# A change to a kernel

A Trainium2 kernel in Tile. Each change is traced through the code before it is run; then its result is given, and at the end why.

## The inputs

From the reference program:

~~~python
D_MODEL = 2048
BATCH = 1
SEQ = 512
DEPTH = 2
DEC_BATCH = 8
DEC_SEQ = 8
PAST_LEN = 4096
PAGE_SIZE = 128
D_MIX = D_MODEL
POOL_WIDTH = D_MIX // 2
POOL_WINDOWS = (2, 4, 8, 16)
POOL_GROUPS = len(POOL_WINDOWS)
POOL_GROUP_DIM = POOL_WIDTH // POOL_GROUPS
POOL_BUF = max(POOL_WINDOWS) - 1
RET_WIDTH = D_MIX - POOL_WIDTH
RET_HEADS = 4
RET_DK = RET_WIDTH // RET_HEADS
RET_DV = RET_WIDTH // RET_HEADS
RET_CHUNK = 128
ROPE_BASE = 10000.0
PLE_DIM = 256
EPS = 1e-6
SPLITS = (POOL_WIDTH, 2 * POOL_WIDTH, 2 * POOL_WIDTH + RET_HEADS * RET_DK,
          2 * POOL_WIDTH + 2 * RET_HEADS * RET_DK, 2 * POOL_WIDTH + 2 * RET_HEADS * RET_DK + RET_WIDTH)
IN_COLS = 2 * POOL_WIDTH + 2 * RET_HEADS * RET_DK + 2 * RET_WIDTH
kernel_name = "hybrid_pool_retention_decoder_step"
_drawn_inputs = setup_inputs
def setup_inputs(seed: int = 0) -> dict:
    key = jax.random.key(seed)
    ks = jax.random.split(key, 20)
    f32 = jnp.float32
    nrm = lambda k, shape, s: jax.random.normal(k, shape, f32) * s
    return {
        "x_prompt": nrm(ks[0], (BATCH, SEQ, D_MODEL), 1.0),
        "x_sample": nrm(ks[1], (DEC_BATCH, DEC_SEQ, D_MODEL), 1.0),
        "state_ret": nrm(ks[2], (DEPTH, DEC_BATCH, RET_HEADS, RET_DK, RET_DV), 0.5),
        "state_pool": nrm(ks[3], (DEPTH, DEC_BATCH, POOL_BUF, POOL_WIDTH), 1.0),
        "p_prompt": nrm(ks[4], (DEPTH, BATCH, SEQ, PLE_DIM), 1.0),
        "p_sample": nrm(ks[5], (DEPTH, DEC_BATCH, DEC_SEQ, PLE_DIM), 1.0),
        "w_in": nrm(ks[6], (DEPTH, D_MODEL, IN_COLS), D_MODEL ** -0.5),
        "w_pool": nrm(ks[7], (DEPTH, POOL_GROUPS, POOL_GROUP_DIM, POOL_GROUP_DIM), POOL_GROUP_DIM ** -0.5),
        "pool_scale": 1.0 + nrm(ks[8], (DEPTH, POOL_WIDTH), 0.02),
        "w_out": nrm(ks[9], (DEPTH, D_MIX, D_MODEL), D_MIX ** -0.5),
        "pre_g": 1.0 + nrm(ks[10], (DEPTH, D_MODEL), 0.02),
        "post_g": 1.0 + nrm(ks[11], (DEPTH, D_MODEL), 0.02),
        "w_ple": nrm(ks[12], (DEPTH, PLE_DIM, D_MODEL), PLE_DIM ** -0.5),
        "ple_g": 1.0 + nrm(ks[13], (DEPTH, D_MODEL), 0.02),
        "w_ple_gate": nrm(ks[14], (DEPTH, D_MODEL, D_MODEL), D_MODEL ** -0.5),
        "b_ple_gate": nrm(ks[15], (DEPTH, D_MODEL), 0.02),
    }
def setup_inputs(seed=0):
    import zlib
    import numpy as np
    out = dict(_drawn_inputs(seed))
    spreads = {}
    factors = {'pool_scale': 12.669, 'post_g': 7.836, 'ple_g': 15.225, 'b_ple_gate': 8.0}
    for name, (base, spread) in spreads.items():
        noise = np.random.default_rng([zlib.crc32(name.encode()), seed]).standard_normal(out[name].shape)
        drawn = base * np.exp(spread * noise) if base else spread * noise
        out[name] = __import__('jax').numpy.asarray(drawn.astype(out[name].dtype))
    for name, factor in factors.items():
        out[name] = (out[name] * factor).astype(out[name].dtype)
    return out
~~~

## The kernel

This version passes the check below.

~~~python
from contextlib import ExitStack
import concourse.bass as bass
import concourse.tile as tile
from concourse import mybir
from concourse._compat import with_exitstack
F32 = mybir.dt.float32
F32R = mybir.dt.float32r
I32 = mybir.dt.int32
AF = mybir.ActivationFunctionType
ALU = mybir.AluOpType
PSUM = bass.MemoryType.PSUM
P = 128
L = 2
KT = 16
NP = 512
NB = 8
NS = 8
NT = NP + NB * NS
HN = NT // 2
QN = NT // 4
NH = 4
DK = 256
WINDOWS = (2, 4, 8, 16)
BUF = 15
SEG = BUF + NS
EW = BUF + NP + NB * SEG
EPS = 1e-6
HB = 32
def half(ap, h):
    return ap[:, h * HN:(h + 1) * HN]
@with_exitstack
def decoder_kernel(ctx: ExitStack, tc: tile.TileContext, a, decay8):
    nc = tc.nc
    sb = ctx.enter_context(tc.tile_pool(name="sb", bufs=1))
    ps = ctx.enter_context(tc.tile_pool(name="ps", bufs=2, space=PSUM))
    BUFS = {"raw": 2, "wh": 5, "wl": 5, "S": 3, "long": 4, "tmp": 4, "d": 4, "part": 4, "x": 4, "u": 6, "g": 2, "smp": 2, "es": 2}
    def buf(tag, shape=(P, NT), dt=F32):
        return sb.tile(list(shape), dt, tag=tag, name=tag, bufs=BUFS.get(tag, 1))
    def slot(i, shape=(P, NT), dt=F32):
        return sb.tile(list(shape), dt, tag=f"m{i}", name=f"m{i}", bufs=1)
    class Ring:
        def __init__(self, first, n):
            self.first, self.n, self.i = first, n, 0
        def tile(self, shape=(P, NT), dt=F32):
            t = slot(self.first + self.i, shape, dt)
            self.i = (self.i + 1) % self.n
            return t
    def tmp():
        return buf("tmp")
    def load_const(name, shape):
        t = sb.tile(shape, F32, name="c_" + name)
        nc.sync.dma_start(out=t, in_=a[name])
        return t
    ones = sb.tile([P, 32], F32, name="ones")
    nc.vector.memset(ones, 1.0)
    pick = sb.tile([P, 4, P], F32, name="pick")
    nc.vector.memset(pick, 0.0)
    for q in range(4):
        nc.vector.memset(pick[32 * q:32 * q + 1, q], 1.0)
    own_rows = sb.tile([P, 4], F32, name="own_rows")
    nc.vector.memset(own_rows, 0.0)
    for r in range(4):
        nc.vector.memset(own_rows[32 * r:32 * r + 32, r:r + 1], 1.0)
    def dram(name, n=KT):
        return [tc.dram_tile([P, NT], F32, name=f"{name}{i}") for i in range(n)]
    x_dram, m_dram = dram("x"), [dram(f"m{l}") for l in range(L)]
    ple_dram = [dram(f"ple{l}") for l in range(L)]
    gate_dram = [dram(f"gate{l}") for l in range(L)]
    operand_dram = [[tc.dram_tile([P, NT], F32R, name=f"operand{l}_{i}") for i in range(28)] for l in range(L)]
    proj_dram = [dram(f"proj{l}", 48) for l in range(L)]
    def split(hi, lo, src, scale=None):
        if scale is None:
            nc.scalar.copy(hi, src)
            return nc.vector.tensor_tensor(out=lo, in0=src, in1=hi.bitcast(F32), op=ALU.subtract)
        else:
            nc.scalar.activation(hi, src, AF.Copy, scale=scale)
            return nc.vector.scalar_tensor_tensor(
                out=lo, in0=src, scalar=scale, in1=hi.bitcast(F32), op0=ALU.mult, op1=ALU.subtract
            )
    last_split = [None]
    def load_weights(src):
        raw = buf("raw", (P, 16, P))
        nc.sync.dma_start(out=raw, in_=src)
        return raw
    def split_part(src):
        hi = buf("wh", (P, 4, P), F32R)
        lo = buf("wl", (P, 4, P), F32R)
        last_split[0] = split(hi, lo, src)
        return hi, lo
    def split_weights(raw, first, n):
        parts = [split_part(raw[:, c:c + 4]) for c in range(first, first + n, 4)]
        return [(parts[k // 4][0][:, k % 4], parts[k // 4][1][:, k % 4]) for k in range(n)]
    def mm3(out, wh, wl, xh, xl, start, stop, **kw):
        nc.tensor.matmul(out, wh, xh, start=start, stop=False, **kw)
        nc.tensor.matmul(out, wh, xl, start=False, stop=False, **kw)
        nc.tensor.matmul(out, wl, xh, start=False, stop=stop, **kw)
    def acc_tile():
        return ps.tile([P, 512], F32, tag="acc", name="acc", bufs=4)
    def mix_tile():
        return ps.tile([P, 512], F32, tag="po", name="po", bufs=2)
    def bank(shape):
        return ps.tile(list(shape), F32, tag="pb", name="pb", bufs=2)
    def gemm(w, xs, new=acc_tile, by_half=False):
        acc = [new()[:, :HN] for _ in range(2)]
        n = len(w)
        for hs in ((0,), (1,)) if by_half else ((0, 1),):
            for i, ((wh, wl), (xh, xl)) in enumerate(zip(w, xs)):
                for passno, (u, v) in enumerate(((wh, xh), (wh, xl), (wl, xh))):
                    for h in hs:
                        nc.tensor.matmul(
                            acc[h], u, v[:, h * HN:(h + 1) * HN],
                            start=(i == 0 and passno == 0), stop=(i == n - 1 and passno == 2),
                        )
        return acc
    def operand_set():
        return {n: [] for n in ("b11", "b12", "t1", "t2", "t3", "t4", "b21", "b22", "src")}
    def order(ops):
        stack = ExitStack()
        for at in ("tail", "tail_act"):
            if at in ops:
                stack.enter_context(tc.issue_after(ops[at].ins))
        return stack
    def own_slots(j):
        return [(lambda dims, i=i: slot(i, dims, F32R)) for i in (j, 4 + 2 * j, 5 + 2 * j, 12 + 2 * j, 13 + 2 * j, 20 + 2 * j, 21 + 2 * j)]
    def early_slots(j):
        return [(lambda dims, i=i: slot(i, dims, F32R)) for i in (j, 16 + 2 * j, 17 + 2 * j, 12 + 2 * j, 13 + 2 * j, 20 + 2 * j, 21 + 2 * j)]
    def spare_slots(j):
        tags = 3 * ["part"] + 2 * ["g"] + ["mask", "long"] if j else ["part"] + 6 * ["u"]
        return [(lambda dims, tag=tag: buf(tag, dims, F32R)) for tag in tags]
    def blocks(xs, pairs=range(4), ops=None, slots=own_slots, plain=None, gain=lambda k: None):
        ops = operand_set() if ops is None else ops
        new, x1 = {}, {}
        for j in pairs:
            new[j] = iter(slots(j))
            with order(ops):
                x1[j] = xs(2 * j)
            o = next(new[j])((P, 2, HN))
            split(o[:, 0], o[:, 1], x1[j][:, :HN], gain(2 * j))
            ops["b11"].append((o[:, 0], o[:, 1]))
            if plain:
                o = buf(plain, (P, 2, HN), F32R)
                split(o[:, 0], o[:, 1], x1[j][:, HN:], gain(2 * j))
                ops["b12"].append((o[:, 0], o[:, 1]))
        for j in pairs:
            with order(ops):
                x2 = xs(2 * j + 1)
            hi, lo = next(new[j])((P, NT)), next(new[j])((P, NT))
            split(hi, lo, x2, gain(2 * j + 1))
            ops["b21"].append((hi[:, :HN], lo[:, :HN]))
            ops["b22"].append((hi[:, HN:], lo[:, HN:]))
            ops["src"].append((x1[j], x2, new[j]))
        return ops
    def block_sums(eng, x1, x2, t12, t34):
        b11, b12 = x1[:, :HN], x1[:, HN:]
        b21, b22 = x2[:, :HN], x2[:, HN:]
        eng.tensor_tensor(out=t12[:, :HN], in0=b12, in1=b11, op=ALU.subtract)
        eng.tensor_tensor(out=t12[:, HN:], in0=b22, in1=t12[:, :HN], op=ALU.subtract)
        eng.tensor_tensor(out=t34[:, :HN], in0=b22, in1=b12, op=ALU.subtract)
        return eng.tensor_tensor(out=t34[:, HN:], in0=b21, in1=t12[:, HN:], op=ALU.subtract)
    def sums_of_blocks(ops, pairs=range(4), tag="u", engines=None, sums=None):
        for j in pairs:
            x1, x2, new = ops["src"][j]
            eng = engines[j] if engines else nc.vector
            if sums:
                t12, t34 = sums(2 * j), sums(2 * j + 1)
            else:
                t12, t34 = (buf(tag) for _ in range(2))
                with order(ops):
                    last = block_sums(eng, x1, x2, t12, t34)
                if eng is nc.vector:
                    ops["tail"] = last
            for src, n1, n2 in ((t12, "t1", "t2"), (t34, "t3", "t4")):
                hi, lo = next(new)((P, NT)), next(new)((P, NT))
                split(hi, lo, src)
                ops[n1].append((hi[:, :HN], lo[:, :HN]))
                ops[n2].append((hi[:, HN:], lo[:, HN:]))
        return ops
    def operands(xs, pairs=range(4), ops=None, tag="u", slots=own_slots):
        ops = operand_set() if ops is None else ops
        for j in pairs:
            blocks(xs, [j], ops, slots)
            sums_of_blocks(ops, [j], tag)
        return ops
    def plain_unit(raw, ops, d0, d1):
        for d, quads in ((d0, (0, 1)), (d1, (2, 3))):
            acc = [acc_tile()[:, :HN] for _ in range(2)]
            for i, quad in enumerate(quads):
                wh, wl = split_part(raw[:, 4 * quad:4 * quad + 4])
                if quad == 1:
                    ops["tail"] = last_split[0]
                for j in range(4):
                    xs = [ops[n][j] for n in (("b11", "b12") if i == 0 else ("b21", "b22"))]
                    for passno in range(3):
                        w = wl if passno == 2 else wh
                        for h in range(2):
                            nc.tensor.matmul(
                                acc[h], w[:, j], xs[h][passno == 1],
                                start=(i == 0 and j == 0 and passno == 0), stop=(i == 1 and j == 3 and passno == 2),
                            )
            for h in range(2):
                ops["tail_act"] = nc.scalar.copy(half(d, h), acc[h])
            yield
    def unit(raw, ops, d0, d1, first, eng):
        a11, a12, a21, a22 = (raw[:, 4 * i:4 * i + 4] for i in range(4))
        def combine(x, y, op, eng):
            s = buf("S", (P, 4, P))
            eng.tensor_tensor(out=s, in0=x, in1=y, op=op)
            return s
        def product(out, w, xs, start):
            wh, wl = split_part(w)
            for j, (xh, xl) in enumerate(xs):
                mm3(out, wh[:, j], wl[:, j], xh, xl, start and j == 0, j == 3, skip_group_check=True)
        def put(dst, src):
            if first:
                ops["tail_act"] = nc.scalar.copy(dst, src)
            else:
                nc.vector.tensor_tensor(out=dst, in0=dst, in1=src, op=ALU.add)
        def add(dst, src):
            return nc.vector.tensor_tensor(out=dst, in0=dst, in1=src, op=ALU.add)
        p, q = acc_tile()[:, :HN], acc_tile()[:, :HN]
        c11, c12, c21, c22 = d0[:, :HN], d0[:, HN:], d1[:, :HN], d1[:, HN:]
        s1 = combine(a21, a22, ALU.add, eng)
        product(p, a11, ops["b11"], True)
        put(c11, p)
        yield
        product(q, s1, ops["t1"], True)
        s2 = combine(s1, a11, ALU.subtract, nc.vector)
        s4 = combine(a12, s2, ALU.subtract, nc.vector)
        product(p, s2, ops["t2"], False)
        put(c12, p)
        s3 = combine(a11, a21, ALU.subtract, nc.vector)
        r = bank((P, HN))
        product(r, a12, ops["b21"], True)
        add(c11, r)
        product(p, s3, ops["t3"], False)
        put(c22, p)
        add(c22, q)
        yield
        product(p, a22, ops["t4"], False)
        put(c21, p)
        product(q, s4, ops["b22"], False)
        ops["tail"] = add(c12, q)
    def run_units(units):
        prev = None
        for u in units:
            next(u)
            if prev:
                next(prev, None)
            next(u)
            prev = u
        next(prev, None)
    def token_sums(sums, src, start, stop):
        for q in range(4):
            nc.tensor.matmul(sums[32 * q:32 * q + 32], ones, src[:, q * QN:(q + 1) * QN], start=start, stop=stop)
    def together(sums, srcs, start, stop):
        for i, src in enumerate(srcs):
            for q in range(4):
                mm = nc.tensor.matmul(
                    sums[32 * q:32 * q + 32], ones, src[:, q * QN:(q + 1) * QN],
                    start=start and i == 0, stop=stop and i == len(srcs) - 1,
                )
                if q == i == 0:
                    after_all(mm, [last_square[0]])
    def rsqrt(out, srcs, n, sums=None):
        if sums is None:
            sums = mix_tile()[:, :QN]
            for i, src in enumerate(srcs):
                token_sums(sums, src, i == 0, i == len(srcs) - 1)
        v, t, r = (w[:, i * QN:(i + 1) * QN] for w in (tmp(),) for i in range(3))
        nc.vector.tensor_scalar(v, sums, 1.0 / n, EPS, op0=ALU.mult, op1=ALU.add)
        nc.vector.tensor_scalar(r.bitcast(I32), v.bitcast(I32), 1, None, op0=ALU.logical_shift_right)
        nc.vector.tensor_scalar(r.bitcast(I32), r.bitcast(I32), -1.0, float(0x5F3759DF), op0=ALU.mult, op1=ALU.add)
        for _ in range(3):
            nc.vector.scalar_tensor_tensor(out=t, in0=r, scalar=-0.5, in1=r, op0=ALU.mult, op1=ALU.mult)
            nc.vector.tensor_tensor(out=t, in0=t, in1=v, op=ALU.mult)
            nc.vector.scalar_tensor_tensor(out=r, in0=t, scalar=1.5, in1=r, op0=ALU.add, op1=ALU.mult)
        for h in range(2):
            rows = mix_tile()[:, :HN]
            for q in (2 * h, 2 * h + 1):
                nc.tensor.matmul(rows[:, (q % 2) * QN:(q % 2 + 1) * QN], pick[:, q], r, start=True, stop=True)
            nc.scalar.copy(half(out, h), rows)
    last_square = [None]
    def after_all(ins, others):
        for other in others:
            tc.add_manual_dep(
                ins.ins, other.ins.name, mybir.DependencyInfo(mybir.DependencyClass.Sync, mybir.DependencyReason.DATA),
                reason="one burst",
            )
    def square(out, src):
        if isinstance(src, list):
            for h in range(2):
                last_square[0] = nc.scalar.activation(half(out, h), src[h], AF.Square)
        else:
            nc.scalar.activation(out, src, AF.Square)
    def square_into(acc, src, first):
        if first:
            square(acc, src)
        else:
            sq = tmp()
            square(sq, src)
            nc.vector.tensor_tensor(out=acc, in0=acc, in1=sq, op=ALU.add)
    warm = buf("mask", (P, 2, P))
    nc.gpsimd.memset(warm, 0.0)
    idle = bank((P, P))
    for _ in range(12):
        nc.tensor.matmul(idle, warm[:, 0], warm[:, 1], start=True, stop=True)
    vec = {"pre_g": sb.tile([P, L, KT], F32, name="c_pre_g")}
    nc.scalar.dma_start(out=vec["pre_g"], in_=a["pre_g"])
    consts = {}
    def load_tables():
        for n in ("post_g", "ple_g", "b_gate"):
            vec[n] = load_const(n, [P, L, KT])
        vec["pool_scale"] = load_const("pool_scale", [P, L, 8])
        consts["ident"] = load_const("ident", [P, P])
        consts["kdec"] = load_const("kdec", [P, NH, 4])
        consts["qdec_s"] = load_const("qdec_s", [P, NH, NS])
        consts["kdec_s"] = load_const("kdec_s", [P, NH, NS])
        consts["mask_s"] = load_const("mask_s", [P, NH, 64])
        consts["invcnt"] = load_const("invcnt", [P, 4, 16])
    def retention_state(l, h, s0_ring, qrep, kst, vst, po_s):
        for bg in range(2):
            s0s, loads = [], []
            for r in range(4):
                s0 = buf("x", (P, 2, DK)) if bg else s0_ring.tile((P, 2, DK))
                loads.append(nc.sync.dma_start(out=s0, in_=a["state_ret"][l, 4 * bg + r, h].rearrange("(t p) e -> p t e", p=P)))
                s0s.append(s0)
            for dt in range(2):
                for r in range(4):
                    b = 4 * bg + r
                    mm = nc.tensor.matmul(
                        po_s[32 * r:32 * r + 32, bg], qrep[:, dt, b * 32:b * 32 + 32], s0s[r][:, dt],
                        start=(dt == 0), stop=(dt == 1),
                    )
                    if dt == 0 and r == 0:
                        after_all(mm, loads)
            for r2 in range(2):
                kz = buf("u", (P, 2, DK), F32R)
                for i in range(2):
                    r = 2 * r2 + i
                    nc.scalar.activation(kz[:, i], kst[:, bg].bitcast(F32), AF.Copy, scale=own_rows[:, r:r + 1])
                for i in range(2):
                    r = 2 * r2 + i
                    s0 = s0s[r]
                    sp = bank((P, 2, DK))
                    for dt in range(2):
                        nc.tensor.matmul(sp[:, dt], kz[:, i, dt * P:(dt + 1) * P], vst[:, bg], start=True, stop=True)
                    nc.vector.scalar_tensor_tensor(out=s0, in0=s0, scalar=decay8[h], in1=sp, op0=ALU.mult, op1=ALU.add)
                    nc.sync.dma_start(out=a["new_ret_s"][l, 4 * bg + r, h].rearrange("(t p) e -> p t e", p=P), in_=s0)
    pairs = []
    for h in range(NH):
        pairs += [8 + h, 12 + h, 16 + h, 20 + h]
    groups = (3, 2, 1, 0)
    for g in groups:
        pairs += [g, 4 + g]
    def in_first(l, raws, ops):
        ss = buf("long") if l == 0 else stats["ss"]
        if l == 0:
            x, key = {}, ("in1", pairs[0])
            raws[key] = buf("raw", (P, 16, P))
            for quad, ks in enumerate(((0,), (2, 4, 6), (1,), (3, 5, 7))):
                if quad < 2:
                    cols = slice(4 * quad, 4 * quad + 4)
                    nc.sync.dma_start(out=raws[key][:, cols], in_=a["w_in1"][l, pairs[0], :, cols])
                for k in ks:
                    x[k] = buf("x" if len(x) < 4 else "part")
                    nc.sync.dma_start(out=x[k], in_=a["x"][:, k])
            nc.sync.dma_start(out=raws[key][:, 8:], in_=a["w_in1"][l, pairs[0], :, 8:])
        def gain(k):
            return vec["pre_g"][:, l, k:k + 1]
        FIRST = 8
        r2 = []
        def rest(k):
            if l == 0:
                t = buf("x")
                nc.sync.dma_start(out=t, in_=a["x"][:, k])
                square_into(ss, t, k == 0)
            t = buf("x")
            nc.sync.dma_start(out=t, in_=a["x"][:, k + 8] if l == 0 else x_dram[k + 8])
            if l == 0:
                square_into(ss, t, False)
            hi, lo = (slot(28 + 2 * k + i, (P, NT), F32R) for i in range(2))
            split(hi, lo, t, scale=vec["pre_g"][:, l, k + 8:k + 9])
            r2.append((hi, lo))
        def tables():
            rB = buf("long")
            rsqrt(rB, [ss], KT * P)
            cos, sin = buf("long"), buf("long")
            nc.sync.dma_start(out=cos, in_=a["cos"])
            nc.sync.dma_start(out=sin, in_=a["sin"])
            nc.vector.tensor_tensor(out=cos, in0=cos, in1=rB, op=ALU.mult)
            nc.vector.tensor_tensor(out=sin, in0=sin, in1=rB, op=ALU.mult)
            return r2, rB, cos, sin
        if ops is None:
            ops = blocks(lambda k: x[k], plain="tmp", gain=gain)
        out = []
        n_plain = 2 if l == 0 else 1
        keys = [("in1", p) for p in pairs] + [("in2", p) for p in pairs[:2]]
        def step(i, pr):
            fetch(l, raws, keys[i:i + 2])
            d = buf("d"), buf("d")
            if i < n_plain:
                yield from plain_unit(raws.pop(("in1", pr)), ops, d[0], d[1])
            else:
                if i == n_plain:
                    if l == 0:
                        for k in range(8):
                            nc.vector.tensor_scalar(x[k], x[k], gain(k), None, op0=ALU.mult)
                    sums_of_blocks(ops, range(2 * l, 4), engines=(nc.vector, nc.vector, nc.gpsimd, nc.gpsimd))
                yield from unit(raws.pop(("in1", pr)), ops, d[0], d[1], True, nc.vector if i >= 6 else nc.gpsimd)
            fetch(l, raws, keys[i + 2:i + 3])
            for c in range(2):
                nc.sync.dma_start(out=proj_dram[l][2 * pr + c], in_=d[c])
            if i == 3 and l == 0:
                load_tables()
            with order(ops):
                if FIRST <= i < FIRST + 8:
                    rest(i - FIRST)
                if i == FIRST + 8:
                    out.append(tables())
        run_units(step(i, pr) for i, pr in enumerate(pairs))
        return out[0]
    def fetch(l, raws, keys):
        for key in keys:
            if key not in raws:
                src = {"in1": "w_in1", "in2": "w_in2", "out": "w_out", "gate1": "w_gate1", "gate2": "w_gate2"}[key[0]]
                ap = a[src][l]
                for i in key[1:]:
                    ap = ap[i]
                raws[key] = load_weights(ap)
    def in_phase(l, raws, r2, rB, cos, sin):
        b_ring, st_ring, rot_ring, s0_ring = Ring(0, 12), Ring(12, 4), Ring(16, 8), Ring(24, 4)
        def columns(pr):
            keys = [("in2", p) for p in pairs] + [("out", 0, 0), ("out", 0, 1)]
            i = keys.index(("in2", pr))
            raw = raws.pop(("in2", pr))
            for c in range(2):
                t = buf("part")
                nc.sync.dma_start(out=t, in_=proj_dram[l][2 * pr + c])
                w = split_weights(raw, 8 * c, 8)
                if c == 1:
                    fetch(l, raws, keys[i + 1:i + 3])
                acc = gemm(w, r2)
                for h in range(2):
                    nc.vector.tensor_tensor(out=half(t, h), in0=acc[h], in1=half(t, h), op=ALU.add)
                yield t
        def rotary(pr):
            x = [rot_ring.tile() for _ in range(2)]
            u = [buf("d") for _ in range(2)]
            for i, t in enumerate(columns(pr)):
                nc.vector.tensor_tensor(out=x[i], in0=t, in1=cos, op=ALU.mult)
                nc.vector.tensor_tensor(out=u[i], in0=t, in1=sin, op=ALU.mult)
            nc.vector.tensor_tensor(out=x[0], in0=x[0], in1=u[1], op=ALU.subtract)
            nc.vector.tensor_tensor(out=x[1], in0=x[1], in1=u[0], op=ALU.add)
            return x
        def silu_gates(pr):
            for t in columns(pr):
                g = buf("g")
                nc.vector.tensor_tensor(out=g, in0=t, in1=rB, op=ALU.mult)
                nc.scalar.activation(g, g, AF.Silu)
                yield g
        def split_prompt(x):
            out = []
            for t in x:
                hi, lo = b_ring.tile((P, NP), F32R), b_ring.tile((P, NP), F32R)
                split(hi, lo, t[:, :NP])
                out.append((hi, lo))
            return out
        def by_batch(t):
            return t.rearrange("p d (b t) -> p (d b) t", t=NS)
        def sample_part(x, name, h):
            t = buf("smp", (P, 2, 64))
            for d in range(2):
                nc.vector.tensor_tensor(
                    out=t[:, d].rearrange("p (b t) -> p b t", t=NS), in0=x[d][:, NP:].rearrange("p (b t) -> p b t", t=NS),
                    in1=consts[name][:, h].unsqueeze(1).broadcast_to([P, NB, NS]), op=ALU.mult,
                )
            return t
        def sample_rows(t, hi_at):
            hi = buf("smph", (P, 2, 64), F32R)
            st = buf("u", (P, 2, 256))
            rep = st.rearrange("p d (b r t) -> p (d b) r t", r=4, t=NS)
            top, low = (slice(0, 2), slice(2, 4)) if hi_at == (0, 1) else (slice(0, 4, 2), slice(1, 4, 2))
            both = [P, 16, 2, NS]
            nc.scalar.copy(hi, t)
            hb = by_batch(hi.bitcast(F32)).unsqueeze(2).broadcast_to(both)
            nc.scalar.copy(rep[:, :, top], hb)
            nc.vector.tensor_tensor(out=rep[:, :, low], in0=by_batch(t).unsqueeze(2).broadcast_to(both), in1=hb, op=ALU.subtract)
            tp = bank((P, 2, DK))
            for bg in range(2):
                for dt in range(2):
                    nc.tensor.transpose(tp[:, bg, dt * P:(dt + 1) * P], st[:, dt, bg * P:(bg + 1) * P], consts["ident"])
            out = buf("u", (P, 2, DK), F32R)
            nc.scalar.copy(out, tp)
            return out
        def token_major(x, scale=None):
            out = []
            for j2 in range(2):
                tp = bank((P, 2, DK))
                for j in range(2):
                    for dt in range(2):
                        c = (2 * j2 + j) * P
                        nc.tensor.transpose(tp[:, j, dt * P:(dt + 1) * P], x[dt][:, c:c + P], consts["ident"])
                hi, lo = b_ring.tile((P, 2, DK), F32R), b_ring.tile((P, 2, DK), F32R)
                if scale is None:
                    split(hi, lo, tp)
                else:
                    for j in range(2):
                        jj = 2 * j2 + j
                        split(hi[:, j], lo[:, j], tp[:, j], scale=scale[:, jj:jj + 1])
                out += [(hi[:, j], lo[:, j]) for j in range(2)]
            return out
        def head(h):
            ident = consts["ident"]
            mask = buf("mask", (P, 640))
            nc.sync.dma_start(out=mask, in_=a["mask_p"][:, h])
            q = rotary(8 + h)
            qs = split_prompt(q)
            qd = sample_part(q, "qdec_s", h)
            qrep = buf("u", (P, 2, 256))
            nc.scalar.copy(
                qrep.rearrange("p d (b r t) -> p (d b) r t", r=4, t=NS),
                by_batch(qd).unsqueeze(2).broadcast_to([P, 16, 4, NS]),
            )
            k = rotary(12 + h)
            ks = split_prompt(k)
            kst = sample_rows(sample_part(k, "kdec_s", h), (0, 2))
            v = [rot_ring.tile() for _ in range(2)]
            for i, t in enumerate(columns(16 + h)):
                nc.vector.tensor_tensor(out=v[i], in0=t, in1=rB, op=ALU.mult)
            vt = token_major(v)
            vc = buf("smp", (P, 2, 64))
            for e in range(2):
                nc.scalar.copy(vc[:, e], v[e][:, NP:])
            vst = sample_rows(vc, (0, 1))
            tp = bank((P, 512))
            for dt in range(2):
                nc.tensor.transpose(tp[:, dt * P:(dt + 1) * P], v[dt][:, NT - P:], ident)
            vs = buf("vs", (P, DK))
            nc.scalar.copy(vs, tp[:, :DK])
            po = [mix_tile() for _ in range(2)]
            for j in range(4):
                c0 = min(j, 2) * P
                n = NP - c0
                sp = bank((P, 512))
                for dt in range(2):
                    mm3(sp[:, :n], ks[dt][0][:, j * P:(j + 1) * P], ks[dt][1][:, j * P:(j + 1) * P],
                        qs[dt][0][:, c0:], qs[dt][1][:, c0:], dt == 0, dt == 1)
                m0 = c0 - j * P + P
                sm = tmp()
                nc.vector.tensor_tensor(out=sm[:, :n], in0=sp[:, :n], in1=mask[:, m0:m0 + n], op=ALU.mult)
                sth, stl = st_ring.tile((P, NP), F32R), st_ring.tile((P, NP), F32R)
                split(sth[:, :n], stl[:, :n], sm[:, :n])
                for e in range(2):
                    mm3(po[e][:, c0:], vt[j][0][:, e * P:(e + 1) * P], vt[j][1][:, e * P:(e + 1) * P],
                        sth[:, :n], stl[:, :n], j == 0, j == 3)
            o = [rot_ring.tile() for _ in range(2)]
            for e in range(2):
                nc.scalar.copy(o[e][:, :NP], po[e])
            pss = bank((P, 512))
            for dt in range(2):
                nc.tensor.matmul(pss[:, :64], k[dt][:, NT - P:], q[dt][:, NP:], start=(dt == 0), stop=(dt == 1))
            sts = buf("sts", (P, 64))
            nc.vector.tensor_tensor(out=sts, in0=pss[:, :64], in1=consts["mask_s"][:, h], op=ALU.mult)
            pot = bank((P, 2, 64))
            for e in range(2):
                nc.tensor.matmul(pot[:, e], vs[:, e * P:(e + 1) * P], sts, start=True, stop=True)
            for e in range(2):
                nc.scalar.copy(o[e][:, NP:], pot[:, e])
            po_s = mix_tile().rearrange("p (g e) -> p g e", g=2)
            retention_state(l, h, s0_ring, qrep, kst, vst, po_s)
            osb = buf("u", (P, 2, DK))
            nc.scalar.copy(osb, po_s)
            pot = bank((P, 2, 2, P))
            for e in range(2):
                for bg in range(2):
                    nc.tensor.transpose(pot[:, e, bg], osb[:, bg, e * P:(e + 1) * P], ident)
            for e in range(2):
                os = o[e][:, NP:].rearrange("p (b t) -> p b t", t=NS)
                new = pot[:, e].rearrange("p g (b r t) -> p (g b) r t", r=4, t=NS)[:, :, 0]
                nc.vector.tensor_tensor(out=os, in0=os, in1=new, op=ALU.add)
            sq, sq2 = tmp(), tmp()
            nc.scalar.activation(sq, o[0], AF.Square)
            nc.scalar.activation(sq2, o[1], AF.Square)
            ro = tmp()
            rsqrt(ro, [sq, sq2], DK)
            for e in range(2):
                nc.vector.tensor_tensor(out=o[e], in0=o[e], in1=ro, op=ALU.mult)
            kt = token_major(k, scale=consts["kdec"][:, h])
            sf = bank((P, 2, DK))
            for dt in range(2):
                for j in range(4):
                    mm3(sf[:, dt], kt[j][0][:, dt * P:(dt + 1) * P], kt[j][1][:, dt * P:(dt + 1) * P],
                        vt[j][0], vt[j][1], j == 0, j == 3)
            so = s0_ring.tile((P, 2, DK))
            nc.scalar.copy(so, sf)
            nc.sync.dma_start(out=a["new_ret_p"][l, h].rearrange("(t p) e -> p t e", p=P), in_=so)
            for i, g in enumerate(silu_gates(20 + h)):
                nc.vector.tensor_tensor(out=o[i], in0=o[i], in1=g, op=ALU.mult)
            sums = [tmp() for _ in range(2)]
            block_sums(nc.vector, *o, *sums)
            both = buf("x", (P, 2, HN), F32R)
            split(both[:, 0], both[:, 1], o[0][:, :HN])
            nc.gpsimd.dma_start(out=operand_dram[l][7 * h], in_=both.rearrange("p a n -> p (a n)"))
            for i, src in enumerate([o[1]] + sums):
                parts = [buf("x", (P, NT), F32R) for _ in range(2)]
                split(*parts, src)
                for k, part in enumerate(parts):
                    nc.gpsimd.dma_start(out=operand_dram[l][7 * h + 1 + 2 * i + k], in_=part)
        def load_operands(j, ops):
            new = own_slots(j)
            tiles = []
            for i in range(7):
                t = new[i]((P, NT))
                nc.gpsimd.dma_start(out=t, in_=operand_dram[l][7 * j + i])
                tiles.append(t)
            ops["b11"].append((tiles[0][:, :HN], tiles[0][:, HN:]))
            for i, names in enumerate((("b21", "b22"), ("t1", "t2"), ("t3", "t4"))):
                hi, lo = tiles[1 + 2 * i:3 + 2 * i]
                for h, name in enumerate(names):
                    ops[name].append((half(hi, h), half(lo, h)))
        def pool_group(g):
            w = WINDOWS[g]
            npool = buf("np", (P, 2, 9, BUF))
            wraw = buf("u", (P, 2, DK))
            nc.sync.dma_start(out=wraw, in_=a["w_pool"][l, g])
            es = buf("u", (P, 2, 16 + NB * SEG))
            nc.vector.memset(es[:, :, :16], 0.0)
            nc.sync.dma_start(out=es[:, :, 16:], in_=a["state_pool"][l, :, 2 * g:2 * g + 2])
            wh, wl = buf("u", (P, 2, DK), F32R), buf("u", (P, 2, DK), F32R)
            split(wh, wl, wraw)
            xs = []
            for i, t in enumerate(columns(g)):
                e = buf("d", (P, 16 + NP))
                nc.vector.memset(e[:, :16], 0.0)
                nc.vector.tensor_tensor(out=e[:, 16:], in0=t[:, :NP], in1=rB[:, :NP], op=ALU.mult)
                seg = es[:, i, 16:].rearrange("p (b s) -> p b s", s=SEG)
                nc.vector.tensor_tensor(
                    out=seg[:, :, BUF:], in0=t[:, NP:].rearrange("p (b s) -> p b s", s=NS),
                    in1=rB[:, NP:].rearrange("p (b s) -> p b s", s=NS), op=ALU.mult,
                )
                nc.scalar.copy(npool[:, i, 0], e[:, NP + 1:])
                nc.scalar.copy(npool[:, i, 1:], seg[:, :, NS:])
                s, ss = tmp(), buf("es", (P, NB, SEG))
                for out, src, n in ((s[:, :NP], e, NP), (ss.rearrange("p b s -> p (b s)"), es[:, i], NB * SEG)):
                    nc.vector.tensor_tensor_scan(out, src[:, 16:], src[:, 16 - w:16 - w + n], 0.0, ALU.add, ALU.subtract)
                p = tmp()
                nc.vector.tensor_tensor(out=p[:, :16], in0=s[:, :16], in1=consts["invcnt"][:, g], op=ALU.mult)
                nc.vector.tensor_tensor(out=p[:, :16], in0=p[:, :16], in1=e[:, 16:32], op=ALU.subtract)
                nc.vector.scalar_tensor_tensor(
                    out=p[:, 16:NP], in0=s[:, 16:NP], scalar=1.0 / w, in1=e[:, 32:], op0=ALU.mult, op1=ALU.subtract
                )
                nc.vector.scalar_tensor_tensor(
                    out=p[:, NP:].rearrange("p (b s) -> p b s", s=NS), in0=ss[:, :, BUF:], scalar=1.0 / w,
                    in1=seg[:, :, BUF:], op0=ALU.mult, op1=ALU.subtract,
                )
                hi, lo = buf("u", (P, NT), F32R), buf("u", (P, NT), F32R)
                split(hi, lo, p)
                xs.append((hi, lo))
            nc.sync.dma_start(out=a["new_pool"][l, :, 2 * g:2 * g + 2], in_=npool)
            for c, gate in enumerate(silu_gates(4 + g)):
                acc = gemm([(wh[:, i, c * P:(c + 1) * P], wl[:, i, c * P:(c + 1) * P]) for i in range(2)], xs, mix_tile)
                kt = 2 * g + c
                y = buf("d")
                for i in range(2):
                    nc.vector.scalar_tensor_tensor(
                        out=half(y, i), in0=acc[i], scalar=vec["pool_scale"][:, l, kt:kt + 1], in1=half(gate, i),
                        op0=ALU.mult, op1=ALU.mult,
                    )
                nc.sync.dma_start(out=m_dram[l][kt], in_=y)
        for h in range(NH):
            head(h)
        out_ops = operand_set()
        for j, g in enumerate(groups):
            pool_group(g)
            load_operands(j, out_ops)
        return out_ops
    def loader(tiles):
        def xs(k):
            t = buf("x")
            nc.sync.dma_start(out=t, in_=tiles[k])
            return t
        return xs
    def out_phase(l, raws, ops_out):
        mo = [None] * KT
        ssm = buf("long")
        keys = [("out", g, p) for g in range(2) for p in range(8)]
        ops = {0: ops_out, 1: operand_set()}
        def out_step(n, g, p):
            cts = (2 * p, 2 * p + 1)
            fetch(l, raws, keys[n:n + 2])
            if g == 0:
                for ct in cts:
                    mo[ct] = slot(28 + ct)
            yield from unit(raws.pop(keys[n]), ops[g], mo[cts[0]], mo[cts[1]], g == 0, nc.gpsimd)
            fetch(l, raws, keys[n + 2:n + 3])
            if g == 0 and 1 <= p < 5:
                j = p - 1
                with order(ops[0]):
                    operands(loader(m_dram[l]), [j], ops[1], tag="d", slots=spare_slots if j < 2 else early_slots)
            if g:
                for ct in cts:
                    if ct < KT - 2:
                        square_into(ssm, mo[ct], ct == 0)
        run_units(out_step(n, *key[1:]) for n, key in enumerate(keys))
        rM = buf("long")
        last = [tmp() for _ in range(2)]
        for i, t in enumerate(last):
            square(t, mo[KT - 2 + i])
        rsqrt(rM, [ssm] + last, KT * P)
        pp = []
        for k in range(2):
            t = buf("x")
            nc.sync.dma_start(out=t, in_=a["p"][l, :, k])
            hi, lo = buf("d", (P, NT), F32R), buf("d", (P, NT), F32R)
            split(hi, lo, t)
            pp.append((hi, lo))
        sums = mix_tile()[:, :QN]
        squares = []
        for c8 in range(2):
            raw = load_weights(a["w_ple"][l, :, c8 * 8:(c8 + 1) * 8].rearrange("p c k n -> p (c k) n"))
            w = split_weights(raw, 0, 16)
            for c in range(8):
                ct = c8 * 8 + c
                acc = gemm(w[2 * c:2 * c + 2], pp)
                t, sq = buf("part"), buf(("tmp", "tmp", "tmp", "tmp", "g", "g", "u", "u")[ct % 8])
                for i in range(2):
                    nc.scalar.copy(half(t, i), acc[i])
                nc.gpsimd.dma_start(out=ple_dram[l][ct], in_=t)
                last_square[0] = nc.scalar.activation(sq, t, AF.Square)
                squares.append(sq)
                if len(squares) == 4:
                    together(sums, squares, ct == 3, ct == KT - 1)
                    squares = []
        def residual(first):
            def xs(k):
                kt = first + k
                m = mo[kt]
                xr = buf("x")
                nc.sync.dma_start(out=xr, in_=a["x"][:, kt] if l == 0 else x_dram[kt])
                nc.vector.scalar_tensor_tensor(
                    out=m, in0=m, scalar=vec["post_g"][:, l, kt:kt + 1], in1=rM, op0=ALU.mult, op1=ALU.mult
                )
                nc.vector.tensor_tensor(out=m, in0=m, in1=xr, op=ALU.add)
                return m
            return xs
        if l < L - 1:
            stats["ss"] = buf("long")
        rP = buf("long")
        def load_embedding(ct):
            pl = buf("x")
            nc.sync.dma_start(out=pl, in_=ple_dram[l][ct])
            return pl
        def gated(ct, t, acc, by_half):
            if ct + 2 < KT:
                pls.append(load_embedding(ct + 2))
            pl = pls[ct]
            nc.vector.scalar_tensor_tensor(
                out=pl, in0=pl, scalar=vec["ple_g"][:, l, ct:ct + 1], in1=rP, op0=ALU.mult, op1=ALU.mult
            )
            for hs in ((0,), (1,)) if by_half else ((0, 1),):
                cols = slice(hs[0] * HN, (hs[-1] + 1) * HN)
                for h in hs:
                    nc.vector.tensor_tensor(out=half(t, h), in0=acc[h], in1=half(t, h), op=ALU.add)
                gate, pc, mc = t[:, cols], pl[:, cols], mo[ct][:, cols]
                nc.scalar.activation(gate, gate, AF.Sigmoid, bias=vec["b_gate"][:, l, ct:ct + 1])
                nc.vector.tensor_tensor(out=pc, in0=pc, in1=gate, op=ALU.mult)
                nc.vector.tensor_tensor(out=mc, in0=mc, in1=pc, op=ALU.add)
                if l == L - 1:
                    nc.sync.dma_start(out=a["y"][:, ct, cols], in_=mc)
            if l < L - 1:
                nc.sync.dma_start(out=x_dram[ct], in_=mo[ct])
                square_into(stats["ss"], mo[ct], ct == 0)
        keys = [("gate1", p) for p in range(8)] + [("gate2", p) for p in range(8)]
        if l < L - 1:
            keys += [("in1", p) for p in pairs[:2]]
        def fetch_gate(n, m):
            for i in range(n, min(m, len(keys))):
                fetch(l if i < 16 else l + 1, raws, keys[i:i + 1])
        gate_ops = blocks(residual(0), plain="u")
        def gate_step(p):
            fetch_gate(p, p + 2)
            d = [buf("d") for _ in range(2)]
            if p < 2:
                yield from plain_unit(raws.pop(("gate1", p)), gate_ops, d[0], d[1])
            else:
                if p == 2:
                    sums_of_blocks(gate_ops, tag="tmp")
                yield from unit(raws.pop(("gate1", p)), gate_ops, d[0], d[1], True, nc.vector if p >= 4 else nc.gpsimd)
            fetch_gate(p + 2, p + 3)
            for c in range(2):
                nc.sync.dma_start(out=gate_dram[l][2 * p + c], in_=d[c])
            if p == 0:
                rsqrt(rP, None, KT * P, sums)
            if p < 4:
                hi, lo = (buf("u" if p < 3 else "g", (P, NT), F32R) for _ in range(2))
            else:
                hi, lo = (slot(m, (P, NT), F32R) for m in ((16, 17), (18, 19), (24, 25), (26, 27))[p - 4])
            with order(gate_ops):
                split(hi, lo, x2(p))
            g2.append((hi, lo))
        x2, g2 = residual(8), []
        run_units(gate_step(p) for p in range(8))
        def next_xs(k):
            nc.scalar.activation(mo[k], mo[k], AF.Copy, scale=vec["pre_g"][:, l + 1, k:k + 1])
            return mo[k]
        next_ops = operand_set() if l < L - 1 else None
        pls = [load_embedding(ct) for ct in range(2)]
        for p in range(8):
            raw = raws.pop(("gate2", p))
            for c in range(2):
                ct = 2 * p + c
                t = buf("part")
                nc.sync.dma_start(out=t, in_=gate_dram[l][ct])
                w = split_weights(raw, 8 * c, 8)
                if c == 1:
                    fetch_gate(p + 9, p + 11)
                by_half = l == L - 1 and ct == KT - 1
                gated(ct, t, gemm(w, g2, by_half=by_half), by_half)
            if l < L - 1 and p >= 4:
                blocks(next_xs, [p - 4], next_ops, plain="d")
                if 5 <= p < 7:
                    sums_of_blocks(next_ops, [p - 5], tag="x")
        return next_ops
    stats = {}
    raws = {}
    ops = None
    for l in range(L):
        state = in_first(l, raws, ops)
        ops = in_phase(l, raws, *state)
        ops = out_phase(l, raws, ops)
def _tables(np):
    f = np.float32
    half = DK // 2
    inv = (10000.0 ** (-(np.arange(half, dtype=f) / f(half))).astype(np.float64)).astype(f)
    pos = np.concatenate([np.arange(NP), 4096 + np.tile(np.arange(NS), NB)]).astype(f)
    ang = (inv[:, None] * pos[None, :]).astype(np.float64)
    lg = np.log(f(1.0) - f(2.0) ** (f(-5.0) - np.arange(NH, dtype=f))).astype(np.float64)
    sc = DK ** -0.5
    p = np.arange(P)
    d = (np.arange(640) - P)[None, :] - p[:, None]
    mask = np.where(d[:, None] >= 0, np.exp(np.maximum(d, 0)[:, None] * lg[None, :, None]) * sc, 0.0)
    tok = np.arange(64)
    t, b = tok % NS, tok // NS
    ds = t[None, :] - t[:, None]
    ok = (b[None, :] == b[:, None]) & (ds >= 0)
    mask_s = np.where(ok[:, None], np.exp(np.maximum(ds, 0)[:, None] * lg[None, :, None]) * sc, 0.0)
    kdec = np.exp((NP - 1 - (p[:, None, None] + P * np.arange(4)[None, None, :])) * lg[None, :, None]) * sc
    ones = np.ones((P, 1, 1))
    qdec_s = ones * np.exp((t[:NS] + 1)[None, :] * lg[:, None])[None]
    kdec_s = ones * (np.exp((NS - 1 - t[:NS])[None, :] * lg[:, None]) * sc)[None]
    w = np.array(WINDOWS)
    invcnt = ones * (1.0 / np.minimum(np.arange(16)[None, :] + 1, w[:, None]))[None]
    tables = {
        "cos": np.cos(ang), "sin": np.sin(ang), "ident": np.eye(P),
        "kdec": kdec, "qdec_s": qdec_s, "kdec_s": kdec_s,
        "mask_s": np.concatenate([np.zeros_like(mask_s), mask_s]), "mask_p": mask, "invcnt": invcnt,
    }
    return {k: np.ascontiguousarray(v.astype(f)) for k, v in tables.items()}, [float(np.exp(NS * g)) for g in lg]
def kernel(x_prompt, x_sample, state_ret, state_pool, p_prompt, p_sample, w_in, w_pool, pool_scale, w_out,
           pre_g, post_g, w_ple, ple_g, w_ple_gate, b_ple_gate):
    import numpy as np
    import concourse.bacc as bacc
    from concourse.bass_utils import run_bass_kernel_spmd
    def cols(w):
        l, k, c = w.shape
        return np.asarray(w).reshape(l, k // P, P, c // P, P).transpose(0, 3, 2, 1, 4)
    def strassen(w):
        l, k, c = w.shape
        w = np.asarray(w).reshape(l, k // (8 * P), 4, 2, P, c // (2 * P), 2, P)
        return w.transpose(0, 1, 5, 4, 6, 3, 2, 7).reshape(l, k // (8 * P), c // (2 * P), P, 16, P)
    def second_half(w):
        l, k, c = w.shape
        w = np.asarray(w).reshape(l, 2, 8, P, c // (2 * P), 2, P)[:, 1]
        return w.transpose(0, 3, 2, 4, 1, 5).reshape(l, c // (2 * P), P, 16, P)
    def per_channel(v):
        return np.asarray(v).reshape(L, -1, P).transpose(2, 0, 1)
    arrays, decay8 = _tables(np)
    x = np.concatenate([np.asarray(x_prompt).reshape(NP, -1), np.asarray(x_sample).reshape(NB * NS, -1)])
    p = np.concatenate([np.asarray(p_prompt).reshape(L, NP, -1), np.asarray(p_sample).reshape(L, NB * NS, -1)], axis=1)
    sp = np.asarray(state_pool).reshape(L, NB, BUF, 8, P).transpose(0, 4, 3, 1, 2)
    sp = np.concatenate([sp, np.zeros(sp.shape[:-1] + (NS,), sp.dtype)], axis=-1)
    arrays.update(
        x=x.T.reshape(KT, P, NT).transpose(1, 0, 2),
        p=p.transpose(0, 2, 1).reshape(L, 2, P, NT).transpose(0, 2, 1, 3),
        state_ret=np.asarray(state_ret),
        state_pool=sp.reshape(L, P, 8, NB * SEG),
        w_in1=strassen(w_in)[:, 0],
        w_in2=second_half(w_in),
        w_out=strassen(w_out)[:, ::-1], w_gate1=strassen(w_ple_gate)[:, 0], w_gate2=second_half(w_ple_gate),
        w_ple=cols(w_ple).transpose(0, 2, 1, 3, 4),
        w_pool=np.asarray(w_pool).reshape(L, 4, 2, P, DK).transpose(0, 1, 3, 2, 4),
        pre_g=per_channel(pre_g), post_g=per_channel(post_g), ple_g=per_channel(ple_g),
        b_gate=per_channel(b_ple_gate), pool_scale=per_channel(pool_scale),
    )
    arrays = {k: np.ascontiguousarray(v) for k, v in arrays.items()}
    outs = {
        "y": (P, KT, NT), "new_ret_p": (L, NH, DK, DK), "new_ret_s": (L, NB, NH, DK, DK), "new_pool": (L, P, 8, 9, BUF),
    }
    nc = bacc.Bacc("TRN2", target_bir_lowering=False, num_devices=1, dynamic_dma_scratch_size=1024)
    aps = {k: nc.dram_tensor("in_" + k, v.shape, mybir.dt.from_np(v.dtype), kind="ExternalInput").ap() for k, v in arrays.items()}
    aps.update({k: nc.dram_tensor("out_" + k, s, F32, kind="ExternalOutput").ap() for k, s in outs.items()})
    with tile.TileContext(nc, schedule_with_timeline_sim=True) as tc:
        decoder_kernel(tc, aps, decay8)
    r = run_bass_kernel_spmd(nc, [{"in_" + k: v for k, v in arrays.items()}], core_ids=[0]).results[0]
    y = np.asarray(r["out_y"]).transpose(2, 1, 0).reshape(NT, KT * P)
    pool = np.asarray(r["out_new_pool"]).transpose(0, 3, 4, 2, 1).reshape(L, 9, BUF, 8 * P)
    return (
        np.ascontiguousarray(y[:NP]).reshape(1, NP, KT * P),
        np.ascontiguousarray(y[NP:]).reshape(NB, NS, KT * P),
        np.asarray(r["out_new_ret_p"]).reshape(L, 1, NH, DK, DK),
        np.ascontiguousarray(pool[:, :1]),
        np.asarray(r["out_new_ret_s"]),
        np.ascontiguousarray(pool[:, 1:]),
    )
~~~

## The check

Each version is built for the chip and then run in the instruction-level simulator with its race detector on. The run must end, and the outputs must be finite and agree with the reference within bounds. A version can fail by a data race, a semaphore race, a deadlock, NaN or inf, wrong values, a read of memory that it has not written, or a refusal by the build. The simulator fills memory that was never written with NaN and refuses most reads of bytes that still belong to an earlier tile. Tile gives a tile its slot at its first write; tiles of one tag take their slots in the order in which the code first writes them, while other ready work may be reordered; a deadlock over slots is found when the kernel is built. The race detector takes semaphore waits and drains, with what follows from them, as order. Queue order serves between TensorE's matmuls and transposes, except in the row-tile case below; on another engine it does not order a compute instruction's write after an earlier compute instruction's read, whatever the distance. It also counts as data races, when nothing orders them, two engines on one PSUM bank and 32-partition quadrant, reads included; two matmuls from different row tiles of one tiling mode into one bank and quadrant; and two Pool instructions in which different Q7 cores both read or both write the same 16 partitions, the cores being counted from each operand's start partition. A wait on an engine's compute instruction covers its earlier compute instructions. Most reads of SBUF or PSUM bytes last written under another tensor's name are refused, padding included.

## Change 1, to the kernel above

~~~diff
--- before.py
+++ after.py
@@ -538,21 +538,45 @@
             vs = buf("vs", (P, DK))
             nc.scalar.copy(vs, tp[:, :DK])
             po = [mix_tile() for _ in range(2)]
+            n = 2 * P
             for j in range(4):
-                c0 = min(j, 2) * P
-                n = NP - c0
+                c0 = j // 2 * n
+                cols = slice(c0, c0 + n)
                 sp = bank((P, 512))
                 for dt in range(2):
                     mm3(sp[:, :n], ks[dt][0][:, j * P:(j + 1) * P], ks[dt][1][:, j * P:(j + 1) * P],
-                        qs[dt][0][:, c0:], qs[dt][1][:, c0:], dt == 0, dt == 1)
+                        qs[dt][0][:, cols], qs[dt][1][:, cols], dt == 0, dt == 1)
                 m0 = c0 - j * P + P
                 sm = tmp()
                 nc.vector.tensor_tensor(out=sm[:, :n], in0=sp[:, :n], in1=mask[:, m0:m0 + n], op=ALU.mult)
                 sth, stl = st_ring.tile((P, NP), F32R), st_ring.tile((P, NP), F32R)
                 split(sth[:, :n], stl[:, :n], sm[:, :n])
                 for e in range(2):
-                    mm3(po[e][:, c0:], vt[j][0][:, e * P:(e + 1) * P], vt[j][1][:, e * P:(e + 1) * P],
-                        sth[:, :n], stl[:, :n], j == 0, j == 3)
+                    mm3(po[e][:, cols], vt[j][0][:, e * P:(e + 1) * P], vt[j][1][:, e * P:(e + 1) * P],
+                        sth[:, :n], stl[:, :n], j % 2 == 0, j == 1, skip_group_check=True)
+            kt = token_major(k, scale=consts["kdec"][:, h])
+            def state_of(js):
+                sf = bank((P, 2, DK))
+                for dt in range(2):
+                    for j in js:
+                        mm3(sf[:, dt], kt[j][0][:, dt * P:(dt + 1) * P], kt[j][1][:, dt * P:(dt + 1) * P],
+                            vt[j][0], vt[j][1], j == js[0], j == js[-1])
+                return sf
+            so = s0_ring.tile((P, 2, DK))
+            nc.scalar.copy(so, state_of((0, 1)))
+            s1h, s1l = (st_ring.tile((P, 2, DK), F32R) for _ in range(2))
+            split(s1h, s1l, so)
+            qb = []
+            for dt in range(2):
+                t = tmp()[:, :n]
+                nc.vector.tensor_tensor(out=t, in0=q[dt][:, n:NP], in1=mask[:, 3 * P:], op=ALU.mult)
+                both = st_ring.tile((P, 2, n), F32R)
+                split(both[:, 0], both[:, 1], t)
+                qb.append((both[:, 0], both[:, 1]))
+            for e in range(2):
+                for dt in range(2):
+                    mm3(po[e][:, n:], s1h[:, dt, e * P:(e + 1) * P], s1l[:, dt, e * P:(e + 1) * P], *qb[dt],
+                        False, dt == 1, skip_group_check=True)
             o = [rot_ring.tile() for _ in range(2)]
             for e in range(2):
                 nc.scalar.copy(o[e][:, :NP], po[e])
@@ -585,14 +609,7 @@
             rsqrt(ro, [sq, sq2], DK)
             for e in range(2):
                 nc.vector.tensor_tensor(out=o[e], in0=o[e], in1=ro, op=ALU.mult)
-            kt = token_major(k, scale=consts["kdec"][:, h])
-            sf = bank((P, 2, DK))
-            for dt in range(2):
-                for j in range(4):
-                    mm3(sf[:, dt], kt[j][0][:, dt * P:(dt + 1) * P], kt[j][1][:, dt * P:(dt + 1) * P],
-                        vt[j][0], vt[j][1], j == 0, j == 3)
-            so = s0_ring.tile((P, 2, DK))
-            nc.scalar.copy(so, sf)
+            nc.vector.tensor_tensor(out=so, in0=so, in1=state_of((2, 3)), op=ALU.add)
             nc.sync.dma_start(out=a["new_ret_p"][l, h].rearrange("(t p) e -> p t e", p=P), in_=so)
             for i, g in enumerate(silu_gates(20 + h)):
                 nc.vector.tensor_tensor(out=o[i], in0=o[i], in1=g, op=ALU.mult)
@@ -839,6 +856,7 @@
     p = np.arange(P)
     d = (np.arange(640) - P)[None, :] - p[:, None]
     mask = np.where(d[:, None] >= 0, np.exp(np.maximum(d, 0)[:, None] * lg[None, :, None]) * sc, 0.0)
+    mask[:, :, 3 * P:] = np.exp((np.arange(2 * P, NP) - (NP - 1))[None, None, :] * lg[None, :, None])
     tok = np.arange(64)
     t, b = tok % NS, tok // NS
     ds = t[None, :] - t[:, None]
~~~

### Trace

1. The diff, hunk by hunk.
 - Score loop: `n` becomes 256, `c0 = j // 2 * n`, and `cols` replaces `c0:`. It touches `sp` (tag `pb`), `sm` (`tmp`), `sth`/`stl` (`st_ring`, m12–m15) and both `po` banks, with new start/stop flags.
 - After the loop: `kt` moves up (`b_ring`, m0–m11). `state_of` takes `pb` banks. `so` is taken from `s0_ring` (m24–m27). `s1h`, `s1l` and two `both` tiles come from `st_ring`, and two tiles from `tmp`. Cross-term matmuls go into `po[e][:, n:]`.
 - After the normalisation: the old `kt`, `sf`, `so` block goes, and `so` is added in place to `state_of((2, 3))`.
 - `_tables`: mask columns 384–639 are replaced by a query decay.

2. Mask indices. For j=0, c0=0 and m0=128, so columns 128–383 are read. For j=1, c0=0 and m0=0 (0–255). For j=2, c0=256 and m0=128. For j=3, m0=0. The score loop never reaches column 384, so the overwritten columns serve only `mask[:, 3 * P:]`, which is 256 wide. In `_tables` the right side has shape (1, 4, 256) and broadcasts into (128, 4, 256). This closes.

3. Mathematics of the cross term. `kdec` holds exp((511−k)·lg)·sc, and the new columns hold exp((q−511)·lg) for q from 256 to 511. The product is exp((q−k)·lg)·sc, the original weight for k < 256. The largest new factor, with head 0's lg ≈ −0.0317, is exp(8.1) ≈ 3300, which is harmless in fp32. `so[p, dt, e]` has d on the partitions, so `s1h[:, dt, e * P:(e + 1) * P]` as stationary operand gives output rows e and contracts d. Arguments to `mm3` line up: `*qb[dt]` fills xh and xl, then False and `dt == 1`. The values are right.

4. PSUM bits in `po[e]`. j=0 starts columns 0–255 and j=1 accumulates there. j=2 has start=True on columns 256–511 of the same bank. Does that spoil the first half? The Trainium skill's PSUM page states that `first_mm` clears the whole bank's bits but not its data. Columns 0–255 receive no matmul after j=1, so their data stay. j=3 and the cross term use start=False on columns whose bits j=2 set, so they add. Same-bank TensorE accesses within one tile keep queue order, and the skill states that matmuls complete in program order. This closes, and the `o` copy reads the finished bank.

5. `st_ring`, four slots. j=0 takes m12, m13; j=1 m14, m15; j=2 m12, m13; j=3 m14, m15. Then `s1h`, `s1l` take m12, m13 and the two `both` tiles take m14, m15. Each old tile's last reader is a `po` matmul of the j loop, earlier in the code and with no need of the new tiles. All twelve allocations per head are a multiple of four. Shapes are 512 elements against 576. No wait closes on itself here.

6. `b_ring`, twelve slots. In head 0, `qs` takes m0–m3, `ks` m4–m7, `vt` m8–m11 and `kt` m0–m3. `qs` is last read in the score loop, before `kt` is written. `kt` and `vt` now live until `state_of((2, 3))`, and nothing else takes from `b_ring` before that; the next head's `qs` takes m4–m7. This closes.

7. `s0_ring = Ring(24, 4)`: does the earlier `so` fit the rotation? In the old order `retention_state` took four tiles (m24, m25, m26, m27) and `so` then took m24, whose old tile was already finished. Now `so = s0_ring.tile((P, 2, DK))` comes first. In head 0:
 - `so`: m24, first written by `nc.scalar.copy(so, state_of((0, 1)))`.
 - bg=0, r=0: m25; r=1: m26; r=2: m27.
 - bg=0, r=3: index has wrapped to 0, so m24 again.
 `slot` passes `bufs=1`, so m24 has one slot. The r=3 tile is first written by `nc.sync.dma_start(out=s0, ...)`, which must wait for `so` to be released. The release of `so` follows all its accessors, including `nc.vector.tensor_tensor(out=so, in0=so, in1=state_of((2, 3)), op=ALU.add)` and the DMA to `new_ret_p`, both after `retention_state` in the code.

8. Could the scheduler run that later add ahead of the blocked load? The add needs the bank of `state_of((2, 3))`, a `pb` tile. Tiles of one tag are first written in code order, so this bank comes after the `pot` of `pot = bank((P, 2, 2, P))`. That `pot` is written by transposes of `osb`; `osb` is copied from `po_s`; and `po_s` needs the matmul with `s0s[3][:, dt]` for bg=0, r=3. `after_all(mm, loads)` even makes the first state matmul wait for all four loads. So:
 - load of r=3 into m24 waits for release of `so`;
 - release waits for the final add;
 - the add waits for the (2, 3) bank, first written after `pot`;
 - `pot` waits for `osb`, hence `po_s`, hence the load of r=3.
 The cycle is closed in head 0 of layer 0, and no reordering of independent work escapes it. Another free m24 does not exist, since five tiles are simultaneously wanted from four slots.

9. Remaining places. The final add reads one PSUM input and one SBUF input on VectorE, which is legal. `t = tmp()[:, :n]` is read only by its `split`, so the four `tmp` buffers turn over. `state_of((0, 1))` holds one `pb` bank until the scalar copy, and two exist. `mask` is loaded at the head's start, before the new read. `n` is not rebound later before `po[e][:, n:]` uses it. None of these adds a second fault.

10. Weighing. Arithmetic, PSUM flags and the other two rings hold. The single fault is the fifth `s0_ring` tile landing on m24 while `so` is alive; it is certain on every schedule and is met when the slots are assigned, before any value is computed. The forecast is a deadlock over slots, found when the kernel is built.

Verdict before the run: it deadlocks (chance of passing: 3 in 100).

### Result

The version deadlocked.

~~~text
DeadlockException: Deadlock detected!
Tile m26_5467 (needed by I-5468, InstDMACopy from kernel.py::325) is waiting for a slot of tag 'm26' (without tag= or offset=, a tile's tag is its name) of pool 'sb' (bufs=1); all of that tag's slots are held by m26_4528.
Tile m27_5469 (needed by I-5470, InstDMACopy from kernel.py::325) is waiting for a slot of tag 'm27' (without tag= or offset=, a tile's tag is its name) of pool 'sb' (bufs=1); all of that tag's slots are held by m27_4530.
Tile mask_5774 (needed by I-5775, InstDMACopy from kernel.py::515) is waiting for a slot of tag 'mask' (without tag= or offset=, a tile's tag is its name) of pool 'sb' (bufs=1); all of that tag's slots are held by mask_4833.
Tile m24_4532 (needed by I-4533, InstDMACopy from kernel.py::325) is waiting for a slot of tag 'm24' (without tag= or offset=, a tile's tag is its name) of pool 'sb' (bufs=1); all of that tag's slots are held by m24_4470.
Tile pb_4558 (needed by I-4559, InstMatmult from kernel.py::346) is waiting for a slot of tag 'pb' (without tag= or offset=, a tile's tag is its name) of pool 'ps' (bufs=2); all of that tag's slots are held by pb_4545, pb_4550.
Tile m10_5124 (needed by I-5126, InstTensorCopy from kernel.py::73) is waiting for a slot of tag 'm10' (without tag= or offset=, a tile's tag is its name) of pool 'sb' (bufs=1); all of that tag's slots are held by m10_4346.
Tile smp_5291 (needed by I-5292, InstTensorCopy from kernel.py::533) is waiting for a slot of tag 'smp' (without tag= or offset=, a tile's tag is its name) of pool 'sb' (bufs=2); all of that tag's slots are held by smp_4979, smp_5128.
Tile part_5929 (needed by I-5930, InstDMACopy from kernel.py::438) is waiting for a slot of tag 'part' (without tag= or offset=, a tile's tag is its name) of pool 'sb' (bufs=4); all of that tag's slots are held by part_5612, part_5678, part_5780, part_5844.
[cut]
~~~

## Trying a fix

Steps 7 and 8 found it: `m24_4532`, the fourth state load at line 325, waits on `m24_4470`, which is `so`, alive until the add of `state_of((2, 3))`. The other printed waits follow from that cycle. `so` can take a slot outside `s0_ring`; `long` has one idle.

~~~diff
--- before.py
+++ after.py
@@ -563,5 +563,5 @@
                             vt[j][0], vt[j][1], j == js[0], j == js[-1])
                 return sf
-            so = s0_ring.tile((P, 2, DK))
+            so = buf("long", (P, 2, DK))
             nc.scalar.copy(so, state_of((0, 1)))
             s1h, s1l = (st_ring.tile((P, 2, DK), F32R) for _ in range(2))
~~~

During the heads `long` holds `rB`, `cos` and `sin`; `ss` ends with `tables()`, so the fourth slot serves one `so` per head, 512 of its 576 elements. The four state loads then take m24 to m27 exactly. Each `so` ends with its output DMA, before the next head needs one. No space is added. The remaining risk is a fault in the split scores or the cross term that the deadlock hid, since no value has yet been checked. Chance of passing: 88 in 100.

The patched version passed the check.

The build now ends and the values agree with the reference, so the run confirms the wrap and that `long` has room; it was not run on a chip. The patch cures the fault for the check and keeps every part of the change. It gives up the idle `long` slot: in heads 1 and 2 `so` first waits for the previous head's store; by head 3's `so` the last use of `cos` and `sin` is past, and their slots can serve too. From the code, tag `d`, which a head otherwise takes only in `rotary`, is another place.

## Why change 1 failed

The rule is that a tile's slot is released only after all the tile's accessors, together with the check's first-write order per tag. Before the change `so` was taken only after `retention_state`, when the state tile that had held its slot needed nothing from `so`; the order of the code alone protected the one-slot tags.

On a chip. The build stops while the instructions are being ordered, so no program exists and nothing reaches a chip.

The trace in hindsight. The forecast was right. Step 7 decided it by counting the wrap of `s0_ring`, and step 8 by closing the wait through `after_all(mm, loads)` and the `pb` order; the message and the patched version bear both out. Step 8 follows the chain through `pot`. The message shows the `pb` tag blocked sooner, at line 346, the `sp` matmul of `retention_state`. The passes in steps 2 to 6 on the mask, the PSUM flags and the other rings rest on code alone for the failing version; the patched version, which keeps those lines, passed.

To carry over. When a tile from a one-slot ring is allocated earlier, count the ring's later allocations up to the tile's last accessor. If the count wraps onto it, check whether that accessor needs work behind the wrapped tile, PSUM tag order included.
